# Hybrid-head attention block with squared-ReLU MLP over 512 tokens

A Trainium2 kernel in Tile, and a series of changes to it. Each change is traced through the code, then its result is given.

The kernel runs a block of 16 attention heads and a squared-ReLU MLP on 512 tokens of width 1024, with the fp32 operands of each weight product split into a high and a low F32R part and multiplied in three matmuls. `Stream` loads weights on the sync queue into `wraw` and `ublk` slots and splits them on the scalar and vector engines ahead of use. `product` accumulates into four `acc` banks, and `attend` issues attention steps between its matmuls, using four `m` banks. The tensor engine keeps program order through `tc.manual_schedule`; other engines are ordered by the scheduler. Reads, writes and slot reuse are tracked, and the waits between engines and DMA queues follow from that.

## The inputs

The reference program's inputs, by name, type and shape:

~~~text
x: float32 [1, 512, 1024]
attn_norm: float32 [1, 1024]
w_in: float32 [1, 1024, 3462]
b_forget: float32 [1, 6]
q_gain: float32 [1, 16, 64]
k_gain: float32 [1, 16, 64]
out_gain: float32 [1, 1024]
w_out: float32 [1, 1024, 1024]
mlp_norm: float32 [1, 1024]
w_up: float32 [1, 1024, 4096]
w_down: float32 [1, 4096, 1024]
~~~

## The kernel

This version passes the check below.

~~~python
import math
from contextlib import ExitStack
from functools import partial
import numpy as np
import concourse.bass as bass
import concourse.tile as tile
from concourse import mybir
from concourse._compat import with_exitstack
F32 = mybir.dt.float32
F32R = mybir.dt.float32r
I32 = mybir.dt.int32
AF = mybir.ActivationFunctionType
ALU = mybir.AluOpType
AX = mybir.AxisListType
P = 128
D = 1024
S = 512
NT = S // P
NK = D // P
DH = 64
DFF = 4096
NFOX = 6
EPS = 1e-6
BIG = 1.0e30
WARM = 8
AHEAD = 2
STATS_AT = 20
N_MOBA, N_DIL = 4, 6
DIL_PAIRS = ((128, 1), (512, 4), (2048, 16))
HEADS = list(range(0, 4)) + list(range(10, 16)) + list(range(4, 10))
GROUPS = ((0, 4, 0), (4, 10, 5), (10, 16, 2))
FOX0 = 10
IN_CHUNKS = (
    ("qk", 0), ("v", 0), ("qk", 1), ("v", 1), ("qk", 2), ("v", 2), ("qk", 3), ("v", 3), ("g", 0),
)
def chunk_columns(kind, i):
    if kind == "qk":
        return [(m * D + DH * h, DH) for m in range(2) for h in HEADS[4 * i : 4 * i + 4]]
    if kind == "v":
        forget = [(3 * D, NFOX)] if i == 2 else []
        return [(2 * D + DH * h, DH) for h in HEADS[4 * i : 4 * i + 4]] + forget
    return [(3 * D + NFOX, NFOX * DH)]
class Stream:
    RAW_BUFS = {"wraw": 3, "ublk": 5}
    def __init__(self, nc, raw_pools, split_pool, ahead):
        self.nc, self.raw_pools, self.split_pool = nc, raw_pools, split_pool
        self.ahead = ahead
        self.pieces = []
        self.groups = []
        self.loads = []
        self.n_loaded = self.n_split = 0
        self.raw, self.parts = {}, {}
        self.busy = {"wraw": [], "ublk": []}
    def add(self, sources, width, gains=None, made=None, ring="wraw"):
        first = len(self.loads)
        for src in sources:
            self.loads.append((ring, src, width))
        count = 1 if made else sources[0].shape[1]
        g = dict(loads=list(range(first, len(self.loads))), count=count, width=width, gains=gains, made=made)
        self.groups.append(g)
        for j in range(count):
            self.pieces.append((len(self.groups) - 1, j))
        return len(self.groups) - 1
    def load_until(self, n):
        while self.n_loaded < min(n, len(self.loads)):
            ring, src, width = self.loads[self.n_loaded]
            if len(self.busy[ring]) >= self.RAW_BUFS[ring] or ring not in self.raw_pools:
                return
            count = src.shape[1]
            t = self.raw_pools[ring].tile([P, 1024], F32, name=ring)[:, : count * width]
            t = t.rearrange("p (c n) -> p c n", n=width)
            self.nc.sync.dma_start(t, src)
            self.raw[self.n_loaded] = t
            self.busy[ring].append(self.n_loaded)
            self.n_loaded += 1
    def release(self, i):
        self.raw.pop(i)
        self.busy[self.loads[i][0]].remove(i)
    def split_group(self, g):
        nc, group = self.nc, self.groups[g]
        if group["loads"]:
            self.load_until(group["loads"][-1] + 1)
        count, width = group["count"], group["width"]
        raw = group["made"]() if group["made"] else self.raw[group["loads"][0]]
        hi = self.split_pool.tile([P, 1024], F32R, name="whi")
        lo = self.split_pool.tile([P, 1024], F32R, name="wlo")
        self.parts[g] = (hi, lo)
        if group["made"]:
            hi, lo = (x.rearrange("p (k n) -> p k n", k=4) for x in (hi, lo))
        else:
            hi, lo = (x[:, : count * width].rearrange("p (c n) -> p c n", n=width) for x in (hi, lo))
        if group["gains"] is None:
            nc.scalar.copy(hi, raw)
            nc.vector.tensor_tensor(lo, raw, hi.bitcast(F32), op=ALU.subtract)
        else:
            for j, gain in enumerate(group["gains"]):
                nc.scalar.activation(hi[:, j], raw[:, j], AF.Copy, scale=gain)
                nc.vector.scalar_tensor_tensor(
                    lo[:, j], raw[:, j], gain, hi[:, j].bitcast(F32), op0=ALU.mult, op1=ALU.subtract
                )
        if not group["made"]:
            self.release(group["loads"][0])
    def split_until(self, n):
        n = min(n, len(self.pieces))
        while n and self.n_split <= self.pieces[n - 1][0]:
            self.split_group(self.n_split)
            self.n_split += 1
    def load_more(self, n):
        g = self.pieces[min(n, len(self.pieces)) - 1][0]
        last = max((x for h in self.groups[: g + 1] for x in h["loads"]), default=-1)
        self.load_until(last + 1)
    def take(self, i):
        self.split_until(i + 1 + self.ahead)
        self.load_more(i + 1 + self.ahead + 6)
        g, j = self.pieces[i]
        hi, lo = self.parts[g]
        w = self.groups[g]["width"]
        return hi[:, j * w : (j + 1) * w], lo[:, j * w : (j + 1) * w]
    def take_made(self, i):
        self.split_until(i + 1 + self.ahead)
        self.load_more(i + 1 + self.ahead + 6)
        return (x.rearrange("p (k n) -> p k n", k=4) for x in self.parts[self.pieces[i][0]])
@with_exitstack
def hymba_block(ctx: ExitStack, tc: tile.TileContext, a, out):
    nc = tc.nc
    PS = bass.MemoryType.PSUM
    const = ctx.enter_context(tc.tile_pool(name="const", bufs=1))
    small = ctx.enter_context(tc.tile_pool(name="small", bufs=2))
    raws = ctx.enter_context(tc.tile_pool(name="raws", bufs=3))
    splits = ctx.enter_context(tc.tile_pool(name="splits", bufs=3))
    psum = ctx.enter_context(tc.tile_pool(name="psum", bufs=4, space=PS))
    dram = ctx.enter_context(tc.tile_pool(name="dram", bufs=1, space=bass.MemoryType.DRAM))
    def bank(tag):
        return psum.tile([P, 512], F32, name=tag, tag=tag)
    gains = const.tile([P, 3, NK], F32, name="gains")
    ident = const.tile([P, P], F32, name="ident")
    identr = const.tile([P, P], F32R, name="identr")
    diag = const.tile([P, P], F32R, name="diag")
    ones = const.tile([P, P], F32, name="ones")
    w = Stream(nc, {"wraw": raws}, splits, AHEAD)
    def runs(src, ks, width, size, gains=None, alone=0):
        first, i = len(w.pieces), 0
        while i < len(ks):
            n = 1
            while i >= alone and n < size and i + n < len(ks) and ks[i + n] == ks[i] + n:
                n += 1
            g = None if gains is None else [gains[:, k : k + 1] for k in ks[i : i + n]]
            w.add([src[:, ks[i] : ks[i] + n, :]], width, gains=g)
            i += n
        return first
    in_first, out_first, down_first, up_first = [], {}, {}, {}
    for c in range(len(IN_CHUNKS)):
        src = a[f"w_in{c}"]
        n = src.shape[2]
        in_first.append(runs(src, list(range(NK)), n, 1024 // n, alone=0 if c else 2))
    OUT_ORDER = [(0, 0, (0, 1, 5, 6, 7)), (1, 0, (0, 1, 5, 6, 7)), (0, 1, (2, 3, 4)), (1, 1, (2, 3, 4))]
    for c, part, ks in OUT_ORDER:
        out_first[c, part] = runs(a["w_out"][c], ks, 512, 2, gains=gains[:, 1])
    up0_first = runs(a["w_up0"], list(range(NK)), 512, 2)
    def made(u, n):
        blocks = BLOCKS[n]
        def f():
            raw = [w.raw[up_load[u, b]] for b in blocks]
            if n in (1, 2, 4):
                t = raw[0]
            else:
                t = mlp_pools["sum"].tile([P, 4, 256], F32, name="wsum")
                if n == 5:
                    nc.vector.tensor_tensor(t, raw[0], raw[1], op=ALU.add)
                elif n == 6:
                    nc.vector.tensor_tensor(t, usum[u, 5], raw[0], op=ALU.subtract)
                elif n == 3:
                    nc.vector.tensor_tensor(t, raw[0], usum[u, 6], op=ALU.subtract)
                else:
                    nc.vector.tensor_tensor(t, raw[0], raw[1], op=ALU.subtract)
                usum[u, n] = t
            for b in blocks:
                if LAST[b] == n:
                    w.release(up_load[u, b])
            return t
        return f
    up_load, usum, mlp_pools = {}, {}, {}
    BLOCKS = {1: (0,), 5: (1, 2), 2: (3,), 6: (0,), 3: (3,), 7: (0, 1), 4: (2,)}
    LAST = {0: 7, 1: 7, 2: 4, 3: 3}
    PERIOD = (1, 5, "d00", 2, 6, "d01", 3, 7, "d10", 4, "d11")
    new = {1: (0,), 5: (1, 2), 2: (3,)}
    for u in range(1, 9):
        for what in PERIOD:
            if isinstance(what, str):
                c, p = int(what[1]), int(what[2])
                k = 4 * (u - 1) + 2 * p
                down_first[u - 1, c, p] = runs(a["w_down"][c], [k, k + 1], 512, 2)
            elif u < 8:
                up_first[u, what] = len(w.pieces)
                for b in new.get(what, ()):
                    up_load[u, b] = len(w.loads) + new[what].index(b)
                w.add([a["w_up"][u - 1, b] for b in new.get(what, ())], 256, made=made(u, what), ring="ublk")
    def product(first, ks, operands, banks_n, done, G=2):
        n = len(ks)
        acc = [None] * banks_n
        head, tail = list(range(min(G, n))), list(range(max(G, n - G), n))
        mid = [k for k in range(n) if k not in head and k not in tail]
        order = [(k, b) for b in range(banks_n) for k in head]
        order += [(k, b) for k in mid for b in range(banks_n)]
        order += [(k, b) for b in range(banks_n) for k in tail]
        if first == 0:
            wh, wl = w.take(0)
            acc = [bank("acc") for _ in range(banks_n)]
            for m in range(3):
                for b in range(banks_n):
                    pairs, view = operands(ks[0], b, wh, wl)
                    lhs, rhs = pairs[m]
                    nc.tensor.matmul(view(acc[b]), lhsT=lhs, rhs=rhs, start=(m == 0), stop=False)
            order = [(k, b) for k, b in order if k > 0]
        for k, b in order:
            wh, wl = w.take(first + k)
            if acc[b] is None:
                acc[b] = bank("acc")
            pairs, view = operands(ks[k], b, wh, wl)
            dst = view(acc[b])
            for m, (lhs, rhs) in enumerate(pairs):
                nc.tensor.matmul(
                    dst, lhsT=lhs, rhs=rhs, start=(k == 0 and m == 0), stop=(k == n - 1 and m == 2)
                )
            if k == n - 1:
                done(b, acc[b])
            yield
    def rsqrt(y, v, n, t=None):
        t = small.tile([P, 32], F32, name="rs_t")[:, :n] if t is None else t
        nc.vector.tensor_scalar(
            y.bitcast(I32), v.bitcast(I32), -0.5, 1597463007.0, op0=ALU.mult, op1=ALU.add
        )
        for _ in range(3):
            nc.vector.scalar_tensor_tensor(t, y, -0.5, v, op0=ALU.mult, op1=ALU.mult)
            nc.vector.tensor_tensor(t, t, y, op=ALU.mult)
            nc.vector.scalar_tensor_tensor(y, t, 1.5, y, op0=ALU.add, op1=ALU.mult)
    p1 = ExitStack()
    xpool = p1.enter_context(tc.tile_pool(name="xpool", bufs=1))
    tokp = p1.enter_context(tc.tile_pool(name="tokp", bufs=5))
    att_stack = ExitStack()
    att = att_stack.enter_context(tc.tile_pool(name="att", bufs=2, side="right"))
    nc.vector.memset(ones, 1.0)
    idle = bank("m")
    for _ in range(WARM):
        nc.tensor.matmul(idle[:, :P], lhsT=ones, rhs=ones, start=True, stop=True)
    w.load_until(1)
    xh = xpool.tile([P, NK, S], F32R, name="xh")
    xl = xpool.tile([P, NK, S], F32R, name="xl")
    xsq = [tokp.tile([P, S], F32, name="qksq", bufs=2) for _ in range(2)]
    def square_x(k):
        if k % 4 == 0:
            nc.scalar.activation(xsq[k // 4], xraw[k], AF.Square)
        else:
            sq = tokp.tile([P, S], F32, name="qkraw", bufs=5)
            nc.scalar.activation(sq, xraw[k], AF.Square)
            (nc.gpsimd, nc.vector)[k // 4].tensor_tensor(xsq[k // 4], xsq[k // 4], sq, op=ALU.add)
    xraw = []
    for k in range(NK):
        xraw.append(att.tile([P, S], F32, name="xraw", tag=f"stk{k % 3}", bufs=3))
        (nc.sync if k else nc.scalar).dma_start(xraw[k], a["xT"][k * P : (k + 1) * P, :])
        if k == 0:
            nc.scalar.dma_start(gains, a["gains"])
            warm = small.tile([P, 1], F32, name="warm", bufs=1)
            nc.scalar.activation(warm, ones[:, :1], AF.Ln)
        w.load_until(min(k + 1, 3))
    for k in range(NK):
        raw, gain = xraw[k], gains[:, 0, k : k + 1]
        if k == 0:
            tc.keep_in_program_order(nc.vector.tensor_scalar(xh[:, k], raw, gain, None, op0=ALU.mult))
        else:
            nc.scalar.activation(xh[:, k], raw, AF.Copy, scale=gain)
        nc.vector.scalar_tensor_tensor(
            xl[:, k], raw, gain, xh[:, k].bitcast(F32), op0=ALU.mult, op1=ALU.subtract
        )
        w.split_until(min(k + 1, 3))
        if k >= 2:
            square_x(k - 2)
    for k in range(NK - 2, NK):
        square_x(k)
    nc.scalar.dma_start(ident, a["ident"])
    mask = tokp.tile([P, S], F32, name="qkraw", bufs=5)[:, :P]
    nc.scalar.dma_start(mask, a["diag"])
    nc.vector.tensor_copy(diag, mask)
    bfb = const.tile([P, NFOX], F32, name="bfb")
    nc.scalar.dma_start(
        bfb, bass.AP(tensor=a["b_forget"].tensor, offset=a["b_forget"].offset, ap=[[0, P], [1, NFOX]])
    )
    ax = const.tile([P, NT], F32, name="ax")
    eax = const.tile([P, NT], F32, name="eax")
    rx = const.tile([P, NT], F32, name="rx")
    def x_stats():
        ps = bank("m")
        for t in range(NT):
            for m in range(2):
                nc.tensor.matmul(
                    ps[:, t : t + 1], lhsT=xsq[m][:, t * P : (t + 1) * P], rhs=ones[:, :1],
                    start=(m == 0), stop=(m == 1),
                )
        nc.vector.tensor_scalar(ax, ps[:, :NT], 1.0 / D, EPS, op0=ALU.mult, op1=ALU.add)
        nc.vector.tensor_scalar(eax, ax, EPS, None, op0=ALU.mult)
        rsqrt(rx, ax, NT)
    nc.vector.tensor_copy(identr, ident)
    o_grp = [att.tile([P, NT, (h1 - h0) * DH], F32, name=f"o{g}", bufs=1) for g, (h0, h1, _) in enumerate(GROUPS)]
    gsig = att.tile([P, NT, NFOX * DH], F32, name="gsig", bufs=1)
    qkst, vst = {}, {}
    cum_d = dram.tile([NFOX, S], F32, name="cum_d")
    def in_operands(n):
        def f(k, t, wh, wl):
            h = xh[:, k, t * P : (t + 1) * P]
            lo = xl[:, k, t * P : (t + 1) * P]
            return ((h, wh), (h, wl), (lo, wh)), lambda acc: acc[:, :n]
        return f
    def qk_done(i):
        state = {}
        def load_gain():
            qg = tokp.tile([P, 256], F32, name="qg", bufs=1)
            kg = tokp.tile([P, 256], F32, name="kg", bufs=1)
            for dst, name in ((qg, "q_gain"), (kg, "k_gain")):
                src = a[name]
                nc.scalar.dma_start(
                    dst, bass.AP(tensor=src.tensor, offset=src.offset + 256 * i, ap=[[0, P], [1, 256]])
                )
            tc.keep_in_program_order(
                nc.vector.scalar_tensor_tensor(kg, qg, -(DH**-0.5), kg, op0=ALU.mult, op1=ALU.mult)
            )
            return kg
        def done(t, acc):
            if t == 0:
                state["kg"] = load_gain()
                state["v"] = small.tile([P, NT, 8], F32, name="qkv")
            raw = tokp.tile([P, 512], F32, name="qkraw", bufs=5)
            sq = tokp.tile([P, 512], F32, name="qksq", bufs=2)
            nc.scalar.activation(sq, acc, AF.Square)
            nc.scalar.copy(raw, acc)
            nc.gpsimd.tensor_tensor(raw[:, 256:], raw[:, 256:], state["kg"], op=ALU.mult)
            ss = small.tile([P, 8], F32, name="qkss")
            nc.vector.tensor_reduce(ss, sq.rearrange("p (h d) -> p h d", d=DH), axis=AX.X, op=ALU.add)
            nc.vector.tensor_scalar(
                state["v"][:, t], ss, 1.0 / DH, eax[:, t : t + 1], op0=ALU.mult, op1=ALU.add
            )
            state[t] = raw.rearrange("p (h d) -> p h d", d=DH)
        def root():
            y = small.tile([P, NT, 8], F32, name="qky")
            rsqrt(y.rearrange("p a b -> p (a b)"), state["v"].rearrange("p a b -> p (a b)"), 32)
            state["y"] = y
        def norm(t):
            raw = state[t]
            nc.vector.tensor_tensor(
                raw, raw, state["y"][:, t].unsqueeze(2).broadcast_to([P, 8, DH]), op=ALU.mult
            )
            split = att.tile([P, 8, 2, DH], F32R, name="qks", bufs=5)
            nc.scalar.copy(split[:, :, 0], raw)
            nc.vector.tensor_tensor(split[:, :, 1], raw, split[:, :, 0].bitcast(F32), op=ALU.subtract)
            qkst[i, t] = split
        return done, root, norm
    fl = const.tile([P, NT, NFOX], F32, name="fl")
    def v_done(i):
        def done(t, acc):
            v = att.tile([P, 4, 2, DH], F32R, name="vs", bufs=8)
            av = acc[:, :256].rearrange("p (h d) -> p h d", d=DH)
            nc.scalar.activation(v[:, :, 0], av, AF.Copy, scale=rx[:, t : t + 1])
            nc.vector.scalar_tensor_tensor(
                v[:, :, 1], av, rx[:, t : t + 1], v[:, :, 0].bitcast(F32),
                op0=ALU.mult, op1=ALU.subtract,
            )
            vst[i, t] = v
            if i == 2:
                nc.vector.scalar_tensor_tensor(
                    fl[:, t], acc[:, 256 : 256 + NFOX], rx[:, t : t + 1], bfb, op0=ALU.mult, op1=ALU.add
                )
                if t == NT - 1:
                    forget()
        return done
    lf = const.tile([P, NT, NFOX], F32, name="lf")
    def forget():
        e = small.tile([P, NT, NFOX], F32, name="fe", bufs=1)
        nc.vector.scalar_tensor_tensor(e, fl, -1.0, fl, op0=ALU.mult, op1=ALU.min)
        nc.scalar.activation(e, e, AF.Exp)
        nc.scalar.activation(e, e, AF.Ln, bias=1.0)
        nc.vector.scalar_tensor_tensor(lf, fl, 0.0, e, op0=ALU.min, op1=ALU.subtract)
    def cumulate():
        pt = bank("m")
        for u in range(NT):
            nc.tensor.transpose(out=pt[:NFOX, u * P : (u + 1) * P], in_=lf[:, u], identity=ident)
        cum = small.tile([NFOX, S], F32, name="cum", bufs=1)
        one = ones[:NFOX, :1].broadcast_to([NFOX, S])
        nc.vector.tensor_tensor_scan(cum, one, pt[:NFOX], 0.0, op0=ALU.mult, op1=ALU.add)
        nc.gpsimd.dma_start(cum_d, cum)
    def g_done(t, acc):
        nc.scalar.activation(gsig[:, t], acc[:, : NFOX * DH], AF.Copy, scale=rx[:, t : t + 1])
    def gate():
        tc.keep_in_program_order(nc.scalar.activation(gsig, gsig, AF.Sigmoid))
    heads = {h: {} for h in range(16)}
    def bias_tiles(h):
        st = heads[h]
        if h >= FOX0:
            ck = att.tile([P, S], F32, name="ck")
            nc.gpsimd.dma_start(
                ck, bass.AP(tensor=cum_d.tensor, offset=cum_d.offset + S * (h - FOX0), ap=[[0, P], [1, S]])
            )
            st["b"] = ck
        else:
            b = att.tile([P, S], F32, name="alibi")
            (nc.sync if h < 2 else nc.gpsimd).dma_start(b, a["alibi"][h])
            st["b"] = b
    def stack_step(h, which):
        def f():
            st = heads[h]
            i, j = divmod(h, 4)
            if which == 0:
                bias_tiles(h)
            ps = bank("m")
            for t in range(NT):
                src = qkst[i, t][:, 4 * which + j].rearrange("p a d -> p (a d)")
                nc.tensor.transpose(out=ps[:, t * P : (t + 1) * P].bitcast(F32R), in_=src, identity=identr)
            dst = att.tile([P, S], F32R, name=f"stk{which}", bufs=3)
            nc.scalar.copy(dst, ps)
            if which == 1:
                other = att.tile([P, S], F32R, name="stk2", bufs=3)
                nc.scalar.dma_start(other[:DH].bitcast(F32), dst[DH:].bitcast(F32))
                nc.scalar.dma_start(other[DH:].bitcast(F32), dst[:DH].bitcast(F32))
                st[2] = other
            st[which] = dst
        return f
    def s_step(h, i):
        def f():
            st = heads[h]
            n = (i + 1) * P
            ps = bank("m")
            for m in (1, 2):
                nc.tensor.matmul(
                    ps[:, :n], lhsT=st[0][:, i * P : (i + 1) * P], rhs=st[m][:, :n],
                    start=(m == 1), stop=(m == 2 and h < FOX0),
                )
            if h >= FOX0:
                nc.tensor.matmul(ps[:, n - P : n], lhsT=identr, rhs=diag, start=False, stop=True)
            if i == 0:
                st["mn"] = small.tile([P, NT], F32, name="mn", bufs=3)
                st["den"] = small.tile([P, NT], F32, name="den", bufs=3)
                st["p"] = {}
            mn = st["mn"][:, i : i + 1]
            bias = st["b"][:, :n] if h >= FOX0 else st["b"][:, S - n :]
            nc.vector.tensor_tensor_reduce(ps[:, :n], ps[:, :n], bias, 1.0, 3.0e38, ALU.add, ALU.min, mn)
            p = att.tile([P, n], F32, name=f"p{i}")
            nc.scalar.activation(p, ps[:, :n], AF.Exp, bias=mn, scale=-1.0, accum_out=st["den"][:, i : i + 1])
            st["p"][i] = p
        return f
    BANKS = (((0, 0), (0, 1), (0, 2), (0, 3)), ((1, 1), (1, 2), (1, 3)), ((2, 2), (2, 3), (3, 3)))
    def pt_step(h, b):
        def f():
            st = heads[h]
            ps = bank("m")
            for n, (j, i) in enumerate(BANKS[b]):
                nc.tensor.transpose(
                    out=ps[:, n * P : (n + 1) * P], in_=st["p"][i][:, j * P : (j + 1) * P], identity=ident
                )
            n = len(BANKS[b]) * P
            hi = att.tile([P, n], F32R, name=f"pth{b}", bufs=1)
            lo = att.tile([P, n], F32R, name=f"ptl{b}", bufs=1)
            nc.scalar.copy(hi, ps[:, :n])
            nc.vector.tensor_tensor(lo, ps[:, :n], hi.bitcast(F32), op=ALU.subtract)
            st["pt", b] = (hi, lo)
        return f
    def av_step(h, half):
        def f():
            st = heads[h]
            if half == 0:
                st["ot"] = bank("m")
            ot = st["ot"]
            blocks = (
                (0, st["pt", 0][half]), (1, st["pt", 1][half]),
                (2, st["pt", 2][half][:, :256]), (3, st["pt", 2][half][:, 256:384]),
            )
            for j, p in blocks:
                v = vst[h // 4, j][:, h % 4].rearrange("p a d -> p (a d)")
                nc.tensor.matmul(
                    ot[:, j * P :], lhsT=v, rhs=p, start=(half == 0 and j == 0), stop=(half == 1 and j == 3)
                )
            if half == 1:
                sb = att.tile([P, S], F32, name="ots")
                nc.scalar.copy(sb, ot)
                st["ots"] = sb
        return f
    def o_step(h):
        def f():
            st = heads[h]
            ps = bank("m")
            for i in range(NT):
                nc.tensor.transpose(out=ps[:, i * P : (i + 1) * P], in_=st["ots"][:, i * P : (i + 1) * P], identity=ident)
            s = small.tile([P, NT, DH], F32, name="osum")
            nc.vector.tensor_reduce(
                s, ps.rearrange("p (i a d) -> p i d a", a=2, d=DH), axis=AX.X, op=ALU.add
            )
            rd = small.tile([P, NT], F32, name="rden")
            nc.vector.reciprocal(rd, st["den"])
            g = 0 if h < 4 else 1 if h < 10 else 2
            c = (h - GROUPS[g][0]) * DH
            nc.gpsimd.tensor_tensor(
                o_grp[g][:, :, c : c + DH], s, rd.unsqueeze(2).broadcast_to([P, NT, DH]), op=ALU.mult
            )
            if h + 1 == GROUPS[g][1]:
                group_norm(g)
        return f
    yT = {0: [att.tile([P, 2, S], F32R, name=f"y0{m}", bufs=1) for m in "hl"]}
    def group_norm(g):
        o = o_grp[g]
        n = o.shape[2]
        ss = small.tile([P, NT], F32, name="oss")
        for t in range(NT):
            junk = att.tile([P, S], F32, name="ots")[:, :n]
            nc.scalar.activation(junk, o[:, t], AF.Square, accum_out=ss[:, t : t + 1])
        v = small.tile([P, NT], F32, name="ov")
        r = small.tile([P, NT], F32, name="orr")
        nc.vector.tensor_scalar(v, ss, 1.0 / n, EPS, op0=ALU.mult, op1=ALU.add)
        rsqrt(r, v, NT)
        for t in range(NT):
            if g == 2:
                nc.vector.scalar_tensor_tensor(
                    o[:, t], o[:, t], r[:, t : t + 1], gsig[:, t], op0=ALU.mult, op1=ALU.mult
                )
            else:
                nc.vector.tensor_scalar(o[:, t], o[:, t], r[:, t : t + 1], None, op0=ALU.mult)
    def y_transpose(g, t):
        n = o_grp[g].shape[2] // P
        ps = bank("m")
        for k in range(n):
            nc.tensor.transpose(out=ps[:, k * P : (k + 1) * P], in_=o_grp[g][:, t, k * P : (k + 1) * P], identity=ident)
        src = ps[:, : n * P].rearrange("p (k q) -> p k q", q=P)
        hi, lo = (y[:, :, t * P : (t + 1) * P] for y in yT[g])
        nc.scalar.copy(hi, src)
        nc.vector.tensor_tensor(lo, src, hi.bitcast(F32), op=ALU.subtract)
    LAG = {"qk": 2, "root": 3, "zero": 0.0, "each": 2.5, "v": 2.5, "f": 5, "stack": 5.5, "s": 3.5, "pt": 3, "av": 3, "free": 1, "cum": 7, "norm": 9}
    COST = {"stack": 0.25, "s": 0.3, "pt": 0.4, "av": 0.6, "o": 0.43, "y": 0.22, "f": 0.43, "root": 0.0, "norm": 0.0, "sig": 0.0}
    steps = []
    def step(key, fn, needs):
        steps.append((key, fn, needs))
    qk_parts = [qk_done(i) for i in range(4)]
    for h in range(16):
        if h % 4 == 0:
            i = h // 4
            step(("root", i, 0), qk_parts[i][1], [(("qk", i), "root")])
            for t in range(NT):
                step(("norm", i, t), partial(qk_parts[i][2], t), [(("root", i, 0), "zero")] + ([(("norm", i, t - 1), "each")] if t else []))
        for m in range(2):
            needs = [(("norm", h // 4, t), "qk") for t in range(NT)] + [(("s", h - 3, i), "free") for i in range(NT)]
            if h >= FOX0:
                needs.append((("f", 0, 0), "zero"))
            step(("stack", h, m), stack_step(h, m), needs)
        for i in range(NT):
            needs = [(("stack", h, m), "stack") for m in range(2)] + [(("pt", h - 2, b), "free") for b in range(3)]
            if h >= FOX0:
                needs.append((("f", 0, 0), "cum"))
            step(("s", h, i), s_step(h, i), needs)
        for b in range(3):
            needs = [(("s", h, i), "s") for i in {i for _, i in BANKS[b]}] + [(("av", h - 1, 1), "free")]
            step(("pt", h, b), pt_step(h, b), needs)
        for half in range(2):
            needs = [(("pt", h, b), "pt") for b in range(3)] + [(("v", h // 4), "v")]
            step(("av", h, half), av_step(h, half), needs)
        step(("o", h, 0), o_step(h), [(("av", h, 1), "av"), (("o", h - 1, 0), "free")])
        if h + 1 == GROUPS[0][1]:
            for t in range(NT):
                step(("y", 0, t), partial(y_transpose, 0, t), [(("o", h, 0), "norm")])
        if h == 15:
            step(("sig", 0, 0), gate, [(("s", 15, NT - 1), "zero"), (("g", 0), "zero")])
        if h == FOX0 - 2:
            step(("f", 0, 0), cumulate, [(("v", 2), "f")])
    clock = 0.0
    credit = 0.0
    issued = {}
    def eligible(s):
        for key, lag in s[2]:
            if key[1] >= 0:
                if key not in issued or issued[key] + LAG[lag] > clock:
                    return False
        return True
    def issue(s):
        nonlocal clock
        steps.remove(s)
        s[1]()
        clock += COST[s[0][0]]
        issued[s[0]] = clock
    def attend(rate, cost):
        nonlocal clock, credit
        clock += cost
        credit = min(credit + rate, 3.0)
        while credit >= 1.0:
            s = next((s for s in steps if eligible(s)), None)
            if s is None:
                return
            issue(s)
            credit -= 1.0 if COST[s[0][0]] else WEIGHT
    def attend_until(key):
        while key not in issued:
            issue(next((s for s in steps if eligible(s)), steps[0]))
    RATE, RATE2 = 1.2, 2.75
    TOKEN = 3 * 0.218
    WEIGHT = 0.25
    tokens = 0
    for c, (kind, i) in enumerate(IN_CHUNKS):
        done = {"g": lambda i: g_done, "qk": lambda i: qk_parts[i][0], "v": v_done}[kind](i)
        n = a[f"w_in{c}"].shape[2]
        for _ in product(in_first[c], list(range(NK)), in_operands(n), NT, done):
            tokens += 1
            if tokens == STATS_AT:
                x_stats()
            attend(RATE * n / 512, TOKEN * n / 512)
        issued[kind, i] = clock
    p1.close()
    xres = ctx.enter_context(tc.tile_pool(name="xres", bufs=1))
    x2 = xres.tile([P, NK, S], F32, name="x2")
    for k in range(0, NK, 2):
        nc.sync.dma_start(
            x2[:, k : k + 2], a["xT"][k * P : (k + 2) * P, :].rearrange("(k p) t -> p k t", p=P)
        )
    p2 = ExitStack()
    ypool = p2.enter_context(tc.tile_pool(name="ypool", bufs=1))
    for g in (1, 2):
        yT[g] = [ypool.tile([P, 3, S], F32R, name=f"y{g}{m}") for m in "hl"]
    y_at = {}
    for g, (h0, h1, k0) in enumerate(GROUPS):
        for k in range((h1 - h0) // 2):
            y_at[k0 + k] = (g, k)
    def out_operands(k, b, wh, wl):
        g, j = y_at[k]
        yh, yl = (y[:, j] for y in yT[g])
        wh, wl = wh[:, b * P : (b + 1) * P], wl[:, b * P : (b + 1) * P]
        return ((wh, yh), (wh, yl), (wl, yh)), lambda acc: acc
    def out_done(c, part):
        def done(b, acc):
            k = 4 * c + b
            dst = x2[:, k]
            nc.vector.tensor_tensor(dst, acc, dst, op=ALU.add)
            if part == 1:
                nc.scalar.activation(zf[:, k], dst, AF.Copy, scale=gains[:, 2, k : k + 1])
                nc.scalar.copy(zh[:, k], zf[:, k])
                nc.vector.tensor_tensor(zl[:, k], zf[:, k], zh[:, k].bitcast(F32), op=ALU.subtract)
                total = ssq[k // 4]
                if k % 4 == 0:
                    nc.scalar.activation(total, dst, AF.Square)
                else:
                    sq = zpool.tile([P, S], F32, name="sq", bufs=4)
                    nc.scalar.activation(sq, dst, AF.Square)
                    nc.gpsimd.dma_start(total, sq, accum_op=ALU.add)
        return done
    attend_until(("o", GROUPS[1][1] - 1, 0))
    for g, at in ((2, len(steps)), (1, 0)):
        for t in range(NT):
            step(("y", g, t), partial(y_transpose, g, t), [(("o", GROUPS[g][1] - 1, 0), "norm")])
            steps.insert(at + t, steps.pop())
    attend_until(("y", 1, NT - 1))
    for c, part, ks in OUT_ORDER[:2]:
        for _ in product(out_first[c, part], ks, out_operands, 4, out_done(c, part)):
            attend(RATE2, TOKEN)
    attend_until(("sig", 0, 0))
    attend_until(("y", 2, NT - 1))
    att_stack.close()
    mlp = ctx.enter_context(tc.tile_pool(name="mlp", bufs=1, side="right"))
    zh = mlp.tile([P, NK, S], F32R, name="zh")
    zl = mlp.tile([P, NK, S], F32R, name="zl")
    v2 = mlp.tile([P, S], F32, name="v2")
    rv = mlp.tile([P, S], F32, name="rv")
    mlp_pools["sum"] = ctx.enter_context(tc.tile_pool(name="wsums", bufs=2, side="right"))
    w.raw_pools["ublk"] = ctx.enter_context(tc.tile_pool(name="ublks", bufs=5, side="right"))
    zstack = ExitStack()
    zpool = zstack.enter_context(tc.tile_pool(name="zfp", bufs=1, side="right"))
    zf = zpool.tile([P, NK, S], F32, name="zf")
    ssq = [v2, rv]
    for c, part, ks in OUT_ORDER[2:]:
        for _ in product(out_first[c, part], ks, out_operands, 4, out_done(c, part)):
            pass
    p2.close()
    tp = ctx.enter_context(tc.tile_pool(name="tsums", bufs=1))
    HALF = S // 2
    lo4, hi4, t0, t1 = slice(0, 4), slice(4, 8), slice(0, HALF), slice(HALF, S)
    zop = {1: (zh[:, lo4, t0], zl[:, lo4, t0]), 2: (zh[:, hi4, t0], zl[:, hi4, t0]), 3: (zh[:, hi4, t1], zl[:, hi4, t1])}
    tsum = {}
    def t_sum(n):
        t = mlp_pools["sum"].tile([P, 4, HALF], F32, name="wsum")
        first, second = {
            5: (zf[:, lo4, t1], zf[:, lo4, t0]),
            6: (zf[:, hi4, t1], tsum.get(5)),
            4: (zf[:, hi4, t0], tsum.get(6)),
            7: (zf[:, hi4, t1], zf[:, lo4, t1]),
        }[n]
        nc.vector.tensor_tensor(t, first, second, op=ALU.subtract)
        tsum[n] = t
        if n == 4:
            hi, lo = zh[:, lo4, t1], zl[:, lo4, t1]
        else:
            hi, lo = (tp.tile([P, 4, HALF], F32R, name=f"t{n}{m}") for m in "hl")
        zop[n] = (hi, lo)
        return n
    def t_split(n):
        hi, lo = zop[n]
        nc.scalar.copy(hi, tsum[n])
        nc.vector.tensor_tensor(lo, tsum[n], hi.bitcast(F32), op=ALU.subtract)
    def x2_stats():
        ps = bank("m")
        for m in range(2):
            nc.tensor.matmul(ps, lhsT=ones, rhs=ssq[m], start=(m == 0), stop=(m == 1))
        nc.vector.tensor_scalar(v2, ps, 1.0 / D, EPS, op0=ALU.mult, op1=ALU.add)
    def scale_x2(k):
        nc.vector.tensor_tensor(x2[:, k], x2[:, k], v2, op=ALU.mult)
    h_at = {}
    def h_tiles(u):
        for p in range(2):
            h_at[u, p] = [hp.tile([P, 2, S], F32R, name=f"h{m}{p}", bufs=2) for m in "hl"]
    def square(c, hi, lo, rows=None):
        nc.vector.scalar_tensor_tensor(c, c, 0.0, c, op0=ALU.max, op1=ALU.mult)
        if rows is not None:
            nc.vector.tensor_tensor(c, c, rows, op=ALU.mult)
        nc.scalar.copy(hi, c)
        nc.vector.tensor_tensor(lo, c, hi.bitcast(F32), op=ALU.subtract)
    def up_operands(k, f, wh, wl):
        wh, wl = wh[:, f * P : (f + 1) * P], wl[:, f * P : (f + 1) * P]
        return ((wh, zh[:, k]), (wh, zl[:, k]), (wl, zh[:, k])), lambda acc: acc
    def up_done(f, acc):
        c = hp.tile([P, S], F32, name="c", bufs=3)
        nc.scalar.copy(c, acc)
        hi, lo = h_at[0, f // 2]
        square(c, hi[:, f % 2], lo[:, f % 2])
    slots = {}
    def up_product(u, n):
        wh, wl = w.take_made(up_first[u, n])
        bh, bl = zop[n]
        slot, first = {1: ("x", True), 6: ("x", False), 7: ("x", False), 4: ("x", False),
                       5: ("v", True), 3: ("v", False), 2: ("y", True)}[n]
        if first:
            slots[slot] = bank("m")
        acc = slots[slot]
        for f in range(2):
            for j in range(4):
                lh, ll = (x[:, j, f * P : (f + 1) * P] for x in (wh, wl))
                for m, (lhs, rhs) in enumerate(((lh, bh[:, j]), (lh, bl[:, j]), (ll, bh[:, j]))):
                    nc.tensor.matmul(
                        acc[:, f * HALF : (f + 1) * HALF], lhsT=lhs, rhs=rhs,
                        start=first and (f, j, m) == (0, 0, 0), stop=(f, j, m) == (1, 3, 2), skip_group_check=True,
                    )
        up_parts(u, n, acc)
    kept = {}
    def keep(name, acc):
        kept[name] = hp.tile([P, S], F32, name=f"m{name}", bufs=1)
        nc.scalar.copy(kept[name], acc)
    def up_parts(u, n, acc):
        add = {2: (1, 0, t0), 3: (6, 0, t1), 7: (5, 1, t1), 4: (None, 1, t0)}
        if n in (1, 5, 6):
            keep(n, acc)
            return
        other, p, cols = add[n]
        c = hp.tile([P, S], F32, name="c", bufs=3)
        if other is None:
            nc.scalar.copy(c, acc)
        else:
            nc.vector.tensor_tensor(c, acc, kept[other], op=ALU.add)
        hi, lo = (x[:, :, cols] for x in h_at[u, p])
        rows = rv[:, cols].unsqueeze(1).broadcast_to([P, 2, HALF]) if u == 7 else None
        square(c.rearrange("p (f t) -> p f t", f=2), hi, lo, rows)
    down_acc = {}
    def down_item(q, c, p):
        hi, lo = h_at[q, p]
        first = down_first[q, c, p]
        if p == 0:
            down_acc[c] = [None] * 4
        for b in range(4):
            if p == 0:
                down_acc[c][b] = bank("acc")
            acc = down_acc[c][b]
            for k in range(2):
                wh, wl = (x[:, b * P : (b + 1) * P] for x in w.take(first + k))
                for m, (lhs, rhs) in enumerate(((wh, hi[:, k]), (wh, lo[:, k]), (wl, hi[:, k]))):
                    nc.tensor.matmul(acc, lhsT=lhs, rhs=rhs, start=(p, k, m) == (0, 0, 0), stop=(p, k, m) == (1, 1, 2))
            if p == 1:
                down_done(q, c, b, acc)
    def down_done(q, c, b, acc):
        rows, dst = out[(4 * c + b) * P : (4 * c + b + 1) * P, :], x2[:, 4 * c + b]
        n = 2 if (q, c, b) == (7, 1, 3) else 1
        for m in range(n):
            cols = slice(m * S // n, (m + 1) * S // n)
            nc.vector.tensor_tensor(dst[:, cols], acc[:, cols], dst[:, cols], op=ALU.add)
            if q == 6:
                nc.vector.tensor_tensor(dst, dst, rv, op=ALU.mult)
            if q == 7:
                (nc.sync, nc.scalar)[m].dma_start(rows[:, cols], dst[:, cols])
    for n, _ in enumerate(product(up0_first, list(range(NK)), up_operands, 4, up_done)):
        if n in (8, 13, 18):
            m = {8: 5, 13: 6, 18: 7}[n]
            t_sum(m), t_split(m)
        if n == 20:
            t_sum(4)
            zstack.close()
            hp = ctx.enter_context(tc.tile_pool(name="hp", bufs=1, side="right"))
            h_tiles(0)
    t_split(4)
    for u in range(1, 9):
        if u < 8:
            h_tiles(u)
        if u == 5:
            tc.keep_in_program_order(nc.vector.reciprocal(rv, v2))
        for what in PERIOD:
            if isinstance(what, str):
                down_item(u - 1, int(what[1]), int(what[2]))
            elif u < 8:
                up_product(u, what)
            if u == 1 and what == 5:
                x2_stats()
            if u == 1 and what in (2, 6):
                for k in range(4):
                    scale_x2(k + (4 if what == 6 else 0))
def bias_tables():
    n = N_MOBA + N_DIL
    slopes = np.exp2(np.float32(-8.0) * np.arange(1, n + 1, dtype=np.float32) / np.float32(n)).astype(np.float32)
    d = np.arange(P)[:, None] + (S - P) - np.arange(S)[None, :]
    count = sum(((d >= 0) & (d <= w) & (d % r == 0)).astype(np.int64) for w, r in DIL_PAIRS)
    out = np.empty((n, P, S), np.float32)
    for h in range(N_MOBA):
        out[h] = np.where(d >= 0, slopes[N_DIL + h] * d.astype(np.float32), BIG)
    logs = np.log(np.maximum(count, 1)).astype(np.float32)
    for h in range(N_DIL):
        out[N_MOBA + h] = np.where(count > 0, slopes[h] * d.astype(np.float32) - logs, BIG)
    return out
def tiles_of(m, width):
    r, c = m.shape
    return np.ascontiguousarray(m.reshape(r // P, P, c // width, width).transpose(2, 1, 0, 3))
def kernel(x, attn_norm, w_in, b_forget, q_gain, k_gain, out_gain, w_out, mlp_norm, w_up, w_down):
    import concourse.bacc as bacc
    from concourse.bass_utils import run_bass_kernel_spmd
    x, w_in = np.asarray(x)[0], np.asarray(w_in)[0]
    up = tiles_of(np.asarray(w_up)[0], 512)
    arrays = {
        "xT": np.ascontiguousarray(x.T),
        "gains": np.ascontiguousarray(
            np.stack([np.asarray(g)[0].reshape(NK, P) for g in (attn_norm, out_gain, mlp_norm)]).transpose(2, 0, 1)
        ),
        "b_forget": np.ascontiguousarray(np.asarray(b_forget)[0]),
        "q_gain": np.ascontiguousarray(np.asarray(q_gain)[0][HEADS].reshape(-1)),
        "k_gain": np.ascontiguousarray(np.asarray(k_gain)[0][HEADS].reshape(-1)),
        "w_out": tiles_of(np.asarray(w_out)[0], 512),
        "w_up0": up[0],
        "w_up": np.ascontiguousarray(
            np.stack(
                [up[1:, :, 4 * kh : 4 * kh + 4, 256 * fh : 256 * fh + 256] for kh, fh in ((0, 0), (0, 1), (1, 1), (1, 0))],
                axis=1,
            )
        ),
        "w_down": tiles_of(np.asarray(w_down)[0], 512),
        "alibi": bias_tables(),
        "ident": np.eye(P, dtype=np.float32),
        "diag": np.where(np.arange(P)[None, :] > np.arange(P)[:, None], BIG, 0.0).astype(np.float32),
    }
    for c, (kind, i) in enumerate(IN_CHUNKS):
        cols = np.concatenate([w_in[:, s : s + n] for s, n in chunk_columns(kind, i)], axis=1)
        arrays[f"w_in{c}"] = tiles_of(cols, cols.shape[1])[0]
    nc = bacc.Bacc("TRN2", target_bir_lowering=False, num_devices=1)
    feeds, aps = {}, {}
    for name, v in arrays.items():
        feeds[f"in_{name}"] = v
        aps[name] = nc.dram_tensor(f"in_{name}", v.shape, mybir.dt.from_np(v.dtype), kind="ExternalInput").ap()
    out = nc.dram_tensor("out_y", (D, S), F32, kind="ExternalOutput").ap()
    with tile.TileContext(nc) as tc, tc.manual_schedule(engines={mybir.EngineType.PE}):
        hymba_block(tc, aps, out)
    r = run_bass_kernel_spmd(nc, [feeds], core_ids=[0])
    return np.ascontiguousarray(r.results[0]["out_y"].reshape(D, S).T).reshape(1, S, D)
~~~

## The check

Each version is built for the chip and then run in the instruction-level simulator with its race detector on. The run must end, and the outputs must be finite and agree with the reference within bounds. A version can fail by a data race (a PSUM bank conflict among them), a semaphore race, a deadlock, NaN or inf, wrong values, a read of memory that it has not written, or a refusal by the build. The simulator fills memory that was never written with NaN and refuses most reads of bytes that still belong to an earlier tile. Tile gives a tile its slot at its first write; tiles of one tag take their slots in the order in which the code first writes them, while other ready work may be reordered; a deadlock over slots is found when the kernel is built.

## Change 1, to the kernel above

~~~diff
--- before.py
+++ after.py
@@ -206,7 +206,7 @@
         if first == 0:
             wh, wl = w.take(0)
             acc = [bank("acc") for _ in range(banks_n)]
-            for m in range(3):
+            for m in (0, 2, 1):
                 for b in range(banks_n):
                     pairs, view = operands(ks[0], b, wh, wl)
                     lhs, rhs = pairs[m]
@@ -240,43 +240,37 @@
     att_stack = ExitStack()
     att = att_stack.enter_context(tc.tile_pool(name="att", bufs=2, side="right"))
     nc.vector.memset(ones, 1.0)
+    warm = small.tile([P, 1], F32, name="warm", bufs=1)
+    nc.scalar.activation(warm, ones[:, :1], AF.Ln)
     idle = bank("m")
     for _ in range(WARM):
         nc.tensor.matmul(idle[:, :P], lhsT=ones, rhs=ones, start=True, stop=True)
+    nc.gpsimd.dma_start(gains, a["gains"])
     w.load_until(1)
     xh = xpool.tile([P, NK, S], F32R, name="xh")
     xl = xpool.tile([P, NK, S], F32R, name="xl")
     xsq = [tokp.tile([P, S], F32, name="qksq", bufs=2) for _ in range(2)]
-    def square_x(k):
-        if k % 4 == 0:
-            nc.scalar.activation(xsq[k // 4], xraw[k], AF.Square)
-        else:
-            sq = tokp.tile([P, S], F32, name="qkraw", bufs=5)
-            nc.scalar.activation(sq, xraw[k], AF.Square)
-            (nc.gpsimd, nc.vector)[k // 4].tensor_tensor(xsq[k // 4], xsq[k // 4], sq, op=ALU.add)
     xraw = []
     for k in range(NK):
         xraw.append(att.tile([P, S], F32, name="xraw", tag=f"stk{k % 3}", bufs=3))
         (nc.sync if k else nc.scalar).dma_start(xraw[k], a["xT"][k * P : (k + 1) * P, :])
-        if k == 0:
-            nc.scalar.dma_start(gains, a["gains"])
-            warm = small.tile([P, 1], F32, name="warm", bufs=1)
-            nc.scalar.activation(warm, ones[:, :1], AF.Ln)
         w.load_until(min(k + 1, 3))
     for k in range(NK):
         raw, gain = xraw[k], gains[:, 0, k : k + 1]
         if k == 0:
-            tc.keep_in_program_order(nc.vector.tensor_scalar(xh[:, k], raw, gain, None, op0=ALU.mult))
+            nc.vector.tensor_scalar(xh[:, k], raw, gain, None, op0=ALU.mult)
         else:
             nc.scalar.activation(xh[:, k], raw, AF.Copy, scale=gain)
         nc.vector.scalar_tensor_tensor(
             xl[:, k], raw, gain, xh[:, k].bitcast(F32), op0=ALU.mult, op1=ALU.subtract
         )
         w.split_until(min(k + 1, 3))
-        if k >= 2:
-            square_x(k - 2)
-    for k in range(NK - 2, NK):
-        square_x(k)
+        if k % 4 == 0:
+            nc.scalar.activation(xsq[k // 4], raw, AF.Square)
+        else:
+            sq = tokp.tile([P, S], F32, name="qkraw", bufs=5)
+            nc.scalar.activation(sq, raw, AF.Square)
+            (nc.gpsimd, nc.vector)[k // 4].tensor_tensor(xsq[k // 4], xsq[k // 4], sq, op=ALU.add)
     nc.scalar.dma_start(ident, a["ident"])
     mask = tokp.tile([P, S], F32, name="qkraw", bufs=5)[:, :P]
     nc.scalar.dma_start(mask, a["diag"])
@@ -291,11 +285,9 @@
     def x_stats():
         ps = bank("m")
         for t in range(NT):
-            for m in range(2):
-                nc.tensor.matmul(
-                    ps[:, t : t + 1], lhsT=xsq[m][:, t * P : (t + 1) * P], rhs=ones[:, :1],
-                    start=(m == 0), stop=(m == 1),
-                )
+            nc.tensor.matmul(
+                ps[:, t : t + 1], lhsT=xsq[0][:, t * P : (t + 1) * P], rhs=ones[:, :1], start=True, stop=True
+            )
         nc.vector.tensor_scalar(ax, ps[:, :NT], 1.0 / D, EPS, op0=ALU.mult, op1=ALU.add)
         nc.vector.tensor_scalar(eax, ax, EPS, None, op0=ALU.mult)
         rsqrt(rx, ax, NT)
@@ -401,7 +393,7 @@
             st["b"] = ck
         else:
             b = att.tile([P, S], F32, name="alibi")
-            (nc.sync if h < 2 else nc.gpsimd).dma_start(b, a["alibi"][h])
+            nc.gpsimd.dma_start(b, a["alibi"][h])
             st["b"] = b
     def stack_step(h, which):
         def f():
~~~

The change reorders the first piece's three products, moves the `gains` load and early `alibi` loads to the gpsimd queue, moves `warm` up, inlines the squaring, and makes `x_stats` use one matmul per token block. Two things are to be checked: whether `gains` is written before the first scaling into `xh` reads it, and whether `xsq[0]` holds the squares of all eight `xraw` tiles when `x_stats` reads it.

`nc.gpsimd.dma_start(gains, a["gains"])` stands before `w.load_until(1)`. The first reader, `nc.vector.tensor_scalar(xh[:, k], raw, gain, None, op0=ALU.mult)`, comes later in the code, as do the scalar-engine scalings for k = 1 to 7. That dependence is tracked, so each reader waits on the load. The Trainium skill's page "DMA: Bandwidth & Descriptors" states that the full count of 16 means all data has landed, for either kind of queue. `gains` is in place.

The squares go to `xsq[k // 4]`: k = 0 to 3 accumulate in `xsq[0]`, k = 4 to 7 in `xsq[1]`. No line adds `xsq[1]` to `xsq[0]`. `x_stats` multiplies only `xsq[0][:, t * P : (t + 1) * P]` by `ones[:, :1]`, so each column of `ps` sums 4 × 128 = 512 channels and is then scaled by `1.0 / D` with D = 1024.

`ax` lacks half of its sum; with equal halves `rx` is √2 too large. `rx` scales the values, `fl` and `gsig`, and the sigmoid of the gate does not cancel the factor. The output is wrong.

Verdict: it gives wrong values.

Result: the version gave wrong values.

~~~text
output 0 (1, 512, 1024): relative error 1.406e-01 (under 2e-2 is asked for); farthest at (0, 345, 430): 6.9976301193237305 for -17.07375144958496
~~~

## Change 2, to the kernel above

~~~diff
--- before.py
+++ after.py
@@ -206,7 +206,7 @@
         if first == 0:
             wh, wl = w.take(0)
             acc = [bank("acc") for _ in range(banks_n)]
-            for m in range(3):
+            for m in (0, 2, 1):
                 for b in range(banks_n):
                     pairs, view = operands(ks[0], b, wh, wl)
                     lhs, rhs = pairs[m]
~~~

The change issues the three products of the first weight piece in the order 0, 2, 1, so the `xl` product precedes the `wl` product. Two things are to be checked: whether the matmul with `start=True` is still the first into each `acc` bank, and whether `xl[:, 0]` can be written without waiting on any matmul that now follows its first read.

`for m in (0, 2, 1)` visits m = 0 first, and the inner loop runs b = 0 to 3 inside it. The flag `start=(m == 0)` follows the value of m, so four `(h, wh)` matmuls open the four `acc` banks. Four `(lo, wh)` and four `(h, wl)` matmuls follow with start false. Each `acc` is 512 fp32 values, one 2 KiB bank. The Trainium skill's page "PSUM — Partial Sum Buffer" says the opening matmul clears the bank's bits and overwrites, and later ones add where the bit is set. All three products are therefore summed, and only their order differs.

`xl[:, 0]` is written by `nc.vector.scalar_tensor_tensor` from `xraw[0]`, `gains` and `xh[:, 0]`. None of these comes from a matmul, and `xl` is the only tile of its name in `xpool`.

The first piece's `wl` is a `wlo` tile; `splits` has three slots, and the preamble splits exactly three groups (pieces 0, 1 and 2 with 3). Its write waits on no matmul either. These matmuls wait on the two vector writes, and neither write waits on a matmul, so no circle forms.

Verdict: it passes the check.

Result: the version passed the check.

## Change 3, on top of change 2

~~~diff
--- before.py
+++ after.py
@@ -24,7 +24,7 @@
 BIG = 1.0e30
 WARM = 8
 AHEAD = 2
-STATS_AT = 20
+STATS_AT = 24
 N_MOBA, N_DIL = 4, 6
 DIL_PAIRS = ((128, 1), (512, 4), (2048, 16))
 HEADS = list(range(0, 4)) + list(range(10, 16)) + list(range(4, 10))
@@ -240,9 +240,12 @@
     att_stack = ExitStack()
     att = att_stack.enter_context(tc.tile_pool(name="att", bufs=2, side="right"))
     nc.vector.memset(ones, 1.0)
+    warm = small.tile([P, 1], F32, name="warm", bufs=1)
+    nc.scalar.activation(warm, ones[:, :1], AF.Ln)
     idle = bank("m")
     for _ in range(WARM):
         nc.tensor.matmul(idle[:, :P], lhsT=ones, rhs=ones, start=True, stop=True)
+    nc.scalar.dma_start(gains, a["gains"])
     w.load_until(1)
     xh = xpool.tile([P, NK, S], F32R, name="xh")
     xl = xpool.tile([P, NK, S], F32R, name="xl")
@@ -258,25 +261,22 @@
     for k in range(NK):
         xraw.append(att.tile([P, S], F32, name="xraw", tag=f"stk{k % 3}", bufs=3))
         (nc.sync if k else nc.scalar).dma_start(xraw[k], a["xT"][k * P : (k + 1) * P, :])
-        if k == 0:
-            nc.scalar.dma_start(gains, a["gains"])
-            warm = small.tile([P, 1], F32, name="warm", bufs=1)
-            nc.scalar.activation(warm, ones[:, :1], AF.Ln)
         w.load_until(min(k + 1, 3))
     for k in range(NK):
         raw, gain = xraw[k], gains[:, 0, k : k + 1]
         if k == 0:
-            tc.keep_in_program_order(nc.vector.tensor_scalar(xh[:, k], raw, gain, None, op0=ALU.mult))
+            nc.vector.tensor_scalar(xh[:, k], raw, gain, None, op0=ALU.mult)
         else:
             nc.scalar.activation(xh[:, k], raw, AF.Copy, scale=gain)
         nc.vector.scalar_tensor_tensor(
             xl[:, k], raw, gain, xh[:, k].bitcast(F32), op0=ALU.mult, op1=ALU.subtract
         )
         w.split_until(min(k + 1, 3))
-        if k >= 2:
-            square_x(k - 2)
-    for k in range(NK - 2, NK):
+        if k >= 3:
+            square_x(k - 3)
+    for k in range(NK - 3, NK):
         square_x(k)
+    nc.vector.tensor_tensor(xsq[0], xsq[0], xsq[1], op=ALU.add)
     nc.scalar.dma_start(ident, a["ident"])
     mask = tokp.tile([P, S], F32, name="qkraw", bufs=5)[:, :P]
     nc.scalar.dma_start(mask, a["diag"])
@@ -291,11 +291,9 @@
     def x_stats():
         ps = bank("m")
         for t in range(NT):
-            for m in range(2):
-                nc.tensor.matmul(
-                    ps[:, t : t + 1], lhsT=xsq[m][:, t * P : (t + 1) * P], rhs=ones[:, :1],
-                    start=(m == 0), stop=(m == 1),
-                )
+            nc.tensor.matmul(
+                ps[:, t : t + 1], lhsT=xsq[0][:, t * P : (t + 1) * P], rhs=ones[:, :1], start=True, stop=True
+            )
         nc.vector.tensor_scalar(ax, ps[:, :NT], 1.0 / D, EPS, op0=ALU.mult, op1=ALU.add)
         nc.vector.tensor_scalar(eax, ax, EPS, None, op0=ALU.mult)
         rsqrt(rx, ax, NT)
~~~

The change raises `STATS_AT` to 24, moves `warm` and the `gains` load up, delays `square_x` by one step, and folds `xsq[1]` into `xsq[0]` for a single matmul per block in `x_stats`. Two things are to be checked: whether `xsq[0]` holds the complete sum when `x_stats` reads it, and whether `x_stats` writes `eax` before any `done` of `qk_done` reads it.

`square_x` sums k = 0 to 3 into `xsq[0]` with gpsimd adds, and k = 4 to 7 into `xsq[1]` with vector adds. Then `nc.vector.tensor_tensor(xsq[0], xsq[0], xsq[1], op=ALU.add)` folds the second into the first. All of it precedes the product loop in the code, and the dependences across engines are tracked. `xsq[0]` is complete when `x_stats` reads it.

For the first chunk `product` drops k = 0 from `order`. The head leaves 4 entries (k = 1), the middle has 4 × 4 = 16 (k = 2 to 5), and the tail runs k = 6 then 7 bank by bank. Token 20 ends the middle. Token 22 is (7, bank 0) and calls `done(0, acc)` before its `yield`; token 24 is (7, bank 1) and calls `done(1, acc)`.

`x_stats` runs only after token 24 is yielded. Both calls have by then issued a `tensor_scalar` reading `eax[:, t : t + 1]`, for t = 0 and t = 1. The sole write of `eax` follows them in the code, so it is ordered after those reads. The vector engine reads `eax` while it is unwritten.

Verdict: it reads memory that it has not written, or goes out of bounds.

Result: the version read memory that it had not written, or went out of bounds.

~~~text
RuntimeError: Attempt to read data for sbuf tensor eax_183 (id: 42) accessed memory that's uninitialized
~~~

## Change 4, to the kernel above

~~~diff
--- before.py
+++ after.py
@@ -266,7 +266,7 @@
     for k in range(NK):
         raw, gain = xraw[k], gains[:, 0, k : k + 1]
         if k == 0:
-            tc.keep_in_program_order(nc.vector.tensor_scalar(xh[:, k], raw, gain, None, op0=ALU.mult))
+            nc.vector.tensor_scalar(xh[:, k], raw, gain, None, op0=ALU.mult)
         else:
             nc.scalar.activation(xh[:, k], raw, AF.Copy, scale=gain)
         nc.vector.scalar_tensor_tensor(
~~~

The change removes `tc.keep_in_program_order` from the vector instruction that writes `xh[:, 0]`, leaving its position to the scheduler. Two things are to be checked: whether tracked dependencies alone place that write before every read of `xh[:, 0]`, and whether every vector order the scheduler may choose lets the `xraw` and `wraw` slots be released without a cycle of waits.

`nc.vector.tensor_scalar(xh[:, k], raw, gain, None, op0=ALU.mult)` at k = 0 is the only writer of `xh[:, 0]`. Its readers come later in the code: the vector instruction that writes `xl[:, 0]`, and the k = 0 matmuls through `h = xh[:, k, t * P : (t + 1) * P]`. Both read-after-write edges are tracked and get waits. The Trainium skill's page "VectorE: DVE Perf Modes" says such a read on the same engine needs one, and the tracked edge supplies it. The pin added no data dependence.

The eight `xraw` tiles use tags `stk0`, `stk1`, `stk2` as 3, 3 and 2 tiles, with `bufs=3` each, so none waits for a slot. The three `wraw` slots are released by the split's scalar copy and vector subtract, and neither reads `xh`.

The unpinned write waits only on the loads of `xraw[0]` and `gains`, and `xh` is the single tile of its name. A fourth `wlo` waits for the piece 0 matmuls, which need `xh[:, 0]`; it is not ready work until that write has been placed. No vector order closes a circle.

Verdict: it passes the check.

Result: the version passed the check.

## Change 5, on top of change 4

~~~diff
--- before.py
+++ after.py
@@ -206,7 +206,7 @@
         if first == 0:
             wh, wl = w.take(0)
             acc = [bank("acc") for _ in range(banks_n)]
-            for m in range(3):
+            for m in (0, 2, 1):
                 for b in range(banks_n):
                     pairs, view = operands(ks[0], b, wh, wl)
                     lhs, rhs = pairs[m]
@@ -240,6 +240,8 @@
     att_stack = ExitStack()
     att = att_stack.enter_context(tc.tile_pool(name="att", bufs=2, side="right"))
     nc.vector.memset(ones, 1.0)
+    warm = small.tile([P, 1], F32, name="warm", bufs=1)
+    nc.scalar.activation(warm, ones[:, :1], AF.Ln)
     idle = bank("m")
     for _ in range(WARM):
         nc.tensor.matmul(idle[:, :P], lhsT=ones, rhs=ones, start=True, stop=True)
@@ -401,7 +403,7 @@
             st["b"] = ck
         else:
             b = att.tile([P, S], F32, name="alibi")
-            (nc.sync if h < 2 else nc.gpsimd).dma_start(b, a["alibi"][h])
+            nc.gpsimd.dma_start(b, a["alibi"][h])
             st["b"] = b
     def stack_step(h, which):
         def f():
~~~

The change reorders the first piece's three products, adds an earlier `warm` tile and activation beside the existing ones, and issues every `alibi` load from gpsimd. Two things are to be checked: whether the two `warm` tiles can take the tag's single slot in turn without a deadlock, and whether the gpsimd `alibi` loads for the first two heads land before `s_step` reads `st["b"]`.

`warm = small.tile([P, 1], F32, name="warm", bufs=1)` now occurs twice, so two tiles share one slot. Each has a single access, the write by `nc.scalar.activation(warm, ones[:, :1], AF.Ln)`, and nothing reads either. The first write needs only the memset of `ones`; once it has run, its tile has no accessor left and the slot is free. The second write follows on the same engine and waits for that release and the same memset. The two take the slot in turn without a circle.

For heads 0 and 1 the load is now `nc.gpsimd.dma_start(b, a["alibi"][h])`. It is issued by `bias_tiles(h)` inside `stack_step(h, 0)`, and the step list requires both `("stack", h, m)` entries before any `("s", h, i)`. The `tensor_tensor_reduce` in `s_step` reads that same tile through `st["b"]`, so it waits for the load's completion on whichever queue issued it. The `att` pool gives `alibi` two slots, so these first two loads wait for no earlier reader.

In `(0, 2, 1)`, m = 0 still opens each bank, and the other two products add to it.

Verdict: it passes the check.

Result: the version passed the check.
